# A change to a kernel

A Trainium2 kernel in raw Bass. Each change is traced through the code before it is run; then its result is given, and at the end why.

## The inputs

From the reference program:

~~~python
D_MODEL = 1024
BATCH = 1
SEQ = 512
DEPTH = 2
HEAD_DIM = 64
ROPE_THETA = 10000.0
Q_BLOCK = 128
A_HEADS = 8
A_KV_HEADS = 2
A_WINDOW = 128
B_HEADS = 4
IDX_HEADS = 4
IDX_DIM = 64
IDX_TOPK_MAX = 256
IDX_W_SCALE = (IDX_HEADS * IDX_DIM) ** -0.5
C_HEADS = 4
C_NOPE = 64
C_ROPE = 32
C_V = 64
C_Q_RANK = 256
C_KV_RANK = 128
A_Q = A_HEADS * HEAD_DIM
A_KV = A_KV_HEADS * HEAD_DIM
B_Q = B_HEADS * HEAD_DIM
B_KV = HEAD_DIM
IDX_Q = IDX_HEADS * IDX_DIM
IN_SPLITS = (A_Q, A_KV, A_KV, B_Q, B_KV, B_KV, IDX_Q, IDX_DIM, IDX_HEADS, C_Q_RANK, C_KV_RANK, C_ROPE)
IN_COLS = A_Q + 2 * A_KV + B_Q + 2 * B_KV + IDX_Q + IDX_DIM + IDX_HEADS + C_Q_RANK + C_KV_RANK + C_ROPE
MIX_WIDTH = A_HEADS * HEAD_DIM + B_HEADS * HEAD_DIM + C_HEADS * C_V
N_EXPERTS = 16
N_GROUPS = 4
EXPERTS_PER_GROUP = N_EXPERTS // N_GROUPS
TOP_K = 2
D_EXPERT = 256
DEEPNORM_ALPHA = (2 * DEPTH) ** 0.25
DEEPNORM_BETA = (8 * DEPTH) ** -0.25
LN_EPS = 1e-5
RMS_EPS = 1e-6
N_A_LAYERS = DEPTH // 2
def setup_inputs(seed=0):
    out = dict(first_inputs(seed))
    for name, value in second_inputs(seed + 1).items():
        if name != "x":
            out[name + "_2"] = value
    return out
def setup_inputs(seed=0):
    import zlib
    import numpy as np
    out = dict(_drawn_inputs(seed))
    spreads = {}
    factors = {'attn_sinks': 6.903, 'c_q_norm_g': 8.0, 'c_kv_norm_g': 8.0}
    for name, (base, spread) in spreads.items():
        noise = np.random.default_rng([zlib.crc32(name.encode()), seed]).standard_normal(out[name].shape)
        drawn = base * np.exp(spread * noise) if base else spread * noise
        out[name] = __import__('jax').numpy.asarray(drawn.astype(out[name].dtype))
    for name, factor in factors.items():
        out[name] = (out[name] * factor).astype(out[name].dtype)
    return out
~~~

## The kernel

This version passes the check below. Parts that the changes do not touch are left out, as marked.

~~~python
from contextlib import ExitStack
import numpy as np
import concourse.bass as bass
from concourse import mybir
F32, F32R, I32 = mybir.dt.float32, mybir.dt.float32r, mybir.dt.int32
ALU = mybir.AluOpType
ACT = mybir.ActivationFunctionType
AX = mybir.AxisListType
P, T, D, L = 128, 512, 1024, 2
KD = D // P
NT = T // P
HD = 64
ALPHA = float((2 * L) ** 0.25)
LN_EPS, RMS_EPS = 1e-5, 1e-6
TOPK = 128
E, TOKG = 16, 4
RING = 2
SLOT = 12 * P + 32
GK = 11
# ... lines 20 to 22 left out
J_ROPE, N_ROPE, J_UP, J_OUT, N_JOBS = 6, 11, 17, 18, 18 + 8
# ... lines 24 to 30 left out
C_IOTA, C_UPPER, C_ONES, C_COL = 0, SLOTS, SLOTS + P, SLOTS + 2 * P
C_THR, C_BASE, C_STEP, C_TILE = C_COL + NTILES, C_COL + NTILES + 3, C_COL + NTILES + 7, C_COL + NTILES + 11
C_COLS = C_TILE + 3
W_FULL, W_KR, W_VA, W_VB, W_UP, W_DOWN = KD * P, KD * 64, KD * P, KD * 68, 12 * P, GK * P
# ... lines 35 to 41 stand in the diff
def build_program(nc, a, out):
    keys_dram = [nc.dram_tensor(f"keys_scratch_{n}", (P, KD * T), F32R, kind="Internal").ap() for n in ("hi", "lo")]
    with ExitStack() as ctx:
        cursor = [(nc.sbuf_base + 63) // 64 * 64]
        def sb(name, shape, dt=F32):
            size = int(np.prod(shape[1:])) * 4
            t = nc.alloc_sbuf_tensor_at(name, shape, dt, offset=cursor[0])
            cursor[0] += (size + 31) // 32 * 32
            assert cursor[0] <= nc.sbuf_usable_end, name
            return t
        def flat(t):
            return t[:, :, :].rearrange("p k t -> p (k t)")
# ... lines 54 to 56 left out
        at_xs_hi = cursor[0]
        xs_hi = sb("xs_hi", [P, KD, T], F32R)
        at_xs_lo = cursor[0]
        xs_lo = sb("xs_lo", [P, KD, T], F32R)
        at_stage = cursor[0]
        stage = sb("w_stage", [P, RING, SLOT])
        at_w_hi = cursor[0]
        w_hi = sb("w_hi", [P, RING, SLOT], F32R)
        at_w_lo = cursor[0]
        w_lo = sb("w_lo", [P, RING, SLOT], F32R)
# ... lines 67 to 71 left out
        tmp = sb("tmp", [P, 2, T])
        at_rot = cursor[0]
# ... lines 74 to 80 left out
        tabs, tabc = sb("rope_tab", [P, 2, T]), sb("rope_tab_c", [P, T])
# ... lines 82 to 92 left out
        qc, kc, krope = sb("q_c", [P, 4, T]), sb("k_c", [P, 4, T]), sb("k_rope", [P, T])
        va, vb, vc = sb("v_a", [P, NT, P]), sb("v_b", [P, NT, 68]), sb("v_c", [P, NT, 256])
# ... lines 95 to 98 left out
        at_cfeat = region1 + N_ROPE * T * 4
        cursor[0] = at_cfeat
        rows_o = sb("rows_o", [P, 2, T])
        sums_a, nmax, sink_e, rinv = (sb(n, [P, 2, 8]) for n in ("prob_sums", "neg_max", "sink_exp", "inv_sums"))
        cursor[0] = region1
        y = sb("y", [P, KD, T])
        cursor[0] += 3 * 2048
        hh = sb("hidden", [P, T])
        cursor[0] = region1 + 18432
        sg = sb("silu", [P, T])
        cursor[0] = region1 + 28672
        region2 = cursor[0]
        hs_hi, hs_lo = sb("h_hi", [P, GK, T], F32R), sb("h_lo", [P, GK, T], F32R)
        cursor[0] = region1
        xg_hi, xg_lo = sb("x_slots_hi", [P, NTILES, D], F32R), sb("x_slots_lo", [P, NTILES, D], F32R)
        region_s = cursor[0]
        sel = sb("sel", [P, NT, SLOTS], F32R)
        cursor[0] = region_s
        selt = sb("sel_t", [P, NTILES, T], F32R)
        gu_stage = [sb("gate_up_stage1", [P, 4, 512])]
        dn_stage = [sb("down_stage0", [P, M_SLOT])]
# ... lines 120 to 126 stand in the diff
        gu_stage = [over(at_stage, "gate_up_stage0", [P, 4, 512])] + gu_stage
        dn_stage = dn_stage + [over(at_stage, "down_stage1", [P, M_SLOT], at=8192)]
        def staged(u):
# ... lines 130 to 135 stand in the diff
            return t[:, :].rearrange("p (c n) -> p c n", c=4)
        m_hi = [over(at_w_hi, f"moe_hi{i}", [P, M_SLOT], F32R, 4096 * i) for i in range(3)] + \
               [over(at_xs_hi, f"moe_hi{i}", [P, M_SLOT], F32R, 4096 * (i - 3)) for i in range(3, 6)]
        m_lo = [over(at_w_lo, f"moe_lo{i}", [P, M_SLOT], F32R, 4096 * i) for i in range(3)] + \
               [over(at_xs_lo, f"moe_lo{i}", [P, M_SLOT], F32R, 4096 * (i - 3)) for i in range(3, 6)]
        xt_hi, xt_lo = over(at_xs_hi, "x_rows_hi", [P, NT, D], F32R), over(at_xs_lo, "x_rows_lo", [P, NT, D], F32R)
        ht_hi, ht_lo = over(at_xs_hi, "h_turned_hi", [P, 2, 256], F32R, 12288), over(at_xs_lo, "h_turned_lo", [P, 2, 256], F32R, 12288)
        gt2 = over(at_sums, "gates_by_slot", [E, SLOTS])
        gates_t = over(at_rstd, "logits", [E, T])
        slot_row = over(at_rstd, "slot_row", [P, T])
        h_slot, sg_slot = over(at_tmp, "h_slot", [P, 2, 256]), over(at_rot, "silu_slot", [P, 2, 256])
        cursor[0] = region2
# ... lines 148 to 150 left out
        cursor[0] = region0
# ... lines 152 to 155 left out
        dprob_a, dprobt_a = sb("d_prob", [P, 3, 768]), sb("d_prob_t", [P, 768])
        dm_hi, dm_lo = sb("d_mix_hi", [P, 4, T], F32R), sb("d_mix_lo", [P, 4, T], F32R)
        region3 = cursor[0]
        ks_hi, ks_lo = sb("k_in_hi", [P, KD, T], F32R), sb("k_in_lo", [P, KD, T], F32R)
        cursor[0] = region3
# ... lines 161 to 166 stand in the diff
        FOUR_LO = [w2_lo[:, 0, :], w2_lo[:, 1, :], w_lo[:, 0, 0:W_FULL], w_lo[:, 1, 0:W_FULL]]
        FOUR_BANKS = (0, 1, 5, 6, 7, 4)
# ... lines 169 to 174 stand in the diff
        w_landed = [sem(f"w_landed{s}") for s in range(RING)]
        w_hi_done = sem("w_hi_done")
        w_split = sem("w_split")
        acc_full = sem("acc_full")
        acc_free = [sem(f"acc_free{b}") for b in range(RING)]
# ... lines 180 to 187 left out
        act_copied, heads_ready, qc_ready = sem("act_copied"), sem("heads_ready"), sem("qc_ready")
# ... lines 189 to 192 left out
        ix_full, ix_relu, ix_used = sem("ix_full"), sem("ix_relu"), sem("ix_used")
# ... lines 194 to 236 left out
        COPIES = 12
# ... lines 238 to 268 left out
        def by_class(t, ordered=False):
# ... lines 270 to 276 left out
        BA, UD = list(batches()), [list(units_d(e)) for e in range(2)]
        UN = [dict(un, B=B, last=i == len(ba["units"]) - 1) for B, ba in enumerate(BA) for i, un in enumerate(ba["units"])]
        LAST = [n for n, un in enumerate(UN) if un["last"]]
        IX = [(qt, h) for qt in range(1, NT) for h in range(4)]
# ... lines 281 to 295 left out
        def _(sp):
            def load(jp, s, n, src):
                sp.wait_ge(w_split, 2 * jp + s + 1)
                sp.dma_start(stage[:, s, 0:n], src).then_inc(w_landed[s], 16)
            for s in range(2):
                half = slice(s * KD // 2, (s + 1) * KD // 2)
# ... lines 302 to 308 stand in the diff
                sp.dma_start(dst, src).then_inc(const_landed, 16)
            for l in range(L):
                j = l * JL
                def first_weights(i):
                    kind, n = FIRST[i]
                    src = {"head": lambda: one(a["w_in"], l * 15 + 4 + n), "c": lambda: one(a["w_in"], l * 15 + n),
                           "va": lambda: one(a["w_in"], l * 15 + 3), "vb": lambda: one(a["w_vb"], l),
                           "kr": lambda: one(a["w_kr"], l), "up": lambda: one(a["w_up"], l)}[kind]()
                    load(j + i // 2, i % 2, F_SIZE[kind], src)
# ... lines 318 to 322 left out
                sp.dma_start(flat(lng), one(a["ln"], l)).then_inc(layer_landed, 16)
# ... lines 324 to 328 left out
                sp.wait_ge(w_split, RING + 2 * (j + JL))
# ... lines 330 to 337 left out
                def gate_up_weights(st, i):
                    if st > 0:
                        sp.wait_ge(gu_lo, l * 4 * STEPS + 4 * (st - 1) + 2 * i + 2)
                    src = a["w_gu"][bass.ds(group_of(st // 4) * 16 + (l * 64 + st % 4 * 4), 4), :, 512 * i:512 * i + 512]
                    sp.dma_start(gu_stage[i][:, :, :], src.rearrange("c p n -> p c n")).then_inc(gu_landed[i], 16)
                def down_weights(st, i):
                    if st > 0:
                        sp.wait_ge((dn_lo, dn_lo_pool)[i], l * STEPS + st)
                    src = a["w_dn"][bass.ds(group_of(st // 4) * 8 + (l * 32 + 4 * i), 4), :, 256 * (st % 4):256 * (st % 4) + 256]
                    sp.dma_start(staged(4 + i), src.rearrange("c p n -> p c n")).then_inc(dn_landed[i], 16)
# ... lines 348 to 365 left out
            for name in SECOND:
# ... lines 367 to 377 left out
                elif name == "pool":
# ... lines 379 to 381 left out
                    sp.dma_start(flat(cnt), a["p_cnt"]).then_inc(late_landed, 16)
# ... lines 383 to 406 left out
        def _(pool):
# ... lines 408 to 421 left out
            for l in range(L):
                ahead = 4 if l > 0 else 2
                pool.wait_ge(w_split, RING + 2 * l * JL + ahead)
# ... lines 425 to 432 stand in the diff
                        for h in range(4):
                            nc.gpsimd.tensor_copy(kc[64:96, h, :], krope[64:96, :]).then_inc(kr_copied, 1)
                        pool.drain()
                add_up(l * 16, x)
                hold(pool, w_split, RING + 2 * (l + 1) * JL)
# ... lines 438 to 443 left out
                for st in range(STEPS):
                    pool.wait_ge(dn_hi, 2 * (l * STEPS + st) + 2)
                    nc.gpsimd.tensor_tensor(m_lo[5][:, :], dn_stage[1][:, :], m_hi[5][:, :].bitcast(F32), ALU.subtract).then_inc(dn_lo_pool, 1)
# ... lines 447 to 453 left out
            for i, ms in enumerate(KEY_TILES):
                hold(pool, hk_split, ms[-1] + 1)
                for half, ahead, d in ((hs_hi, w2_hi, keys_dram[0]), (hs_lo, w2_lo, keys_dram[1])):
                    src = flat(ahead)[:, 0:3 * T] if i == 0 else flat(half)[:, (GK - KD + ms[0]) * T:(GK - KD + ms[-1] + 1) * T]
                    pool.dma_start(d[:, ms[0] * T:(ms[-1] + 1) * T], src).then_inc(hk_stored[i], 16)
# ... lines 459 to 462 left out
            for t, d in ((ks_hi, keys_dram[0]), (ks_lo, keys_dram[1])):
                pool.dma_start(flat(t), d).then_inc(hk_landed, 16)
            add_up(SQ["dilated"])
            hold(pool, place_free, L + 3)
            pool.dma_start(flat(mask_d), a["mask_d"]).then_inc(mask_landed, 16)
# ... lines 468 to 470 left out
        def _(pe):
            def three(o, lh, ll, rh, rl_, start, stop):
                pe.matmul(o, lh, rh, start=start, stop=False)
                pe.matmul(o, lh, rl_, start=False, stop=False)
                return pe.matmul(o, ll, rh, start=False, stop=stop)
            def begin(jp, s, ap, b):
                pe.wait_ge(w_split, 2 * jp + s + 1 + RING)
                pe.wait_ge(acc_free[b], ap + 1)
# ... lines 479 to 692 left out
            def moe(l, c):
# ... lines 694 to 778 left out
                def back(m, tiles):
# ... lines 780 to 785 left out
                    if NTILES - 1 in tiles:
                        last.then_inc(acc_full, 1)
                pe.wait_ge(selt_ready, (l + 1) * NTILES)
                pe.wait_ge(ys_split, (l + 1) * NTILES - 1)
                for m in range(KD):
                    pe.wait_ge(acc_free[m % 2], c + 17 + m // 2 + 1)
# ... lines 792 to 800 left out
            for l in range(L):
                j, c = l * JL, l * AL
                def index_scores(n):
                    qt, h = IX[n]
                    if n == 0:
                        pe.wait_ge(heads_ready, l * N_ROPE + 3)
                        pe.wait_ge(act_copied, l * COPIES + 1)
                    if n == 1 and l > 0:
                        pe.wait_ge(acc_free[0], c + 4)
                    if n >= 2:
                        pe.wait_ge(ix_relu, l * len(IX) + n - 1)
                    r = slice(64 * (h % 2), 64 * (h % 2) + 64)
# ... lines 813 to 819 left out
                for i in range(2 if l == 0 else 4, 17):
                    late = {2: 2, 3: 2}.get(i // 2, 0) if l > 0 else 0
                    job(j + i // 2, i % 2, c + i // 2 - late, i % 2, xs_hi, xs_lo, M={"kr": 64, "vb": 68}.get(FIRST[i][0], P),
# ... lines 823 to 829 stand in the diff
                        stats(l, [sum2, sum1])
                    if i == 12:
                        spread(3 * l, [RB, MB])
                    for n in range(12):
# ... lines 834 to 858 stand in the diff
                pe.wait_ge(heads_ready, l * N_ROPE + N_ROPE)
                pe.wait_ge(ix_relu, l * len(IX) + len(IX))
                pe.wait_ge(act_copied, l * COPIES + COPIES)
                pe.wait_ge(qc_ready, l * 4 + 4)
# ... lines 863 to 884 left out
                pe.wait_ge(acc_free[1], c + 17)
# ... lines 886 to 898 left out
                last.then_inc(acc_full, 1)
# ... lines 900 to 959 left out
            def dilated():
                j, c = JS["dilated"], AS["dilated"]
                def two_pairs(p2):
                    n_rope, n_unit, n_v = L * N_ROPE + p2 * 12, L * UNITS + p2 * 16, p2 * 6
                    for e in range(2):
# ... lines 965 to 967 left out
                        for i in range(6):
                            hi, lo = (xs_hi, xs_lo) if i < 3 else (ks_hi, ks_lo)
# ... lines 970 to 1005 left out
        def _(act):
            copy = lambda o, i: nc.scalar.activation(o, i, ACT.Copy)
            def split(jp, s, n, free_at=None):
                act.wait_ge(w_landed[s], 16 * jp + 16)
                if free_at is not None:
                    act.wait_ge(acc_full, free_at)
                copy(w_hi[:, s, 0:n], stage[:, s, 0:n]).then_inc(w_hi_done, 1)
# ... lines 1013 to 1020 left out
            def take_x(name):
                for m in range(KD):
                    act.wait_ge(x_new, X_NEW[name] + m + 1)
                    t, hi = x[:, m, :], xs_hi[:, m, :]
                    if name == "dilated":
                        t, hi = by_class(t), by_class(hi, True)
# ... lines 1027 to 1051 left out
            def attend(l):
# ... lines 1053 to 1067 left out
                for n in range(N + 6):
# ... lines 1069 to 1076 left out
                    if n - 4 in LAST:
                        B = LAST.index(n - 4)
# ... lines 1079 to 1155 left out
            def moe(l):
                gu0, st0 = l * 4 * STEPS, l * STEPS
                def hi(st, u):
# ... lines 1159 to 1172 left out
                copy(g_hi[:, :], rt[:, 0, :]).then_inc(g_hi_done, 1)
                by_tile = lambda ap: ap.rearrange("p (a n) -> p a n", n=P)
                for k in range(KD):
                    b, at = 4 * (k % 2), slice(k * P, k * P + P)
                    act.wait_ge(xg_full, 4 * (l * KD + k) + 1)
                    copy(xg_hi[:, 0:NT, at], by_tile(ps[:, b, :])).then_inc(xg_by_act, 1)
                    act.wait_ge(xg_full, 4 * (l * KD + k) + 4)
                    copy(xg_lo[:, NT:NTILES, at], by_tile(ps[:, b + 3, 0:SLOTS - T])).then_inc(xg_by_act, 1)
# ... lines 1181 to 1183 left out
                copy(gt2[:, T:SLOTS], ps[0:E, 1, 0:SLOTS - T]).then_inc(gt_copied, 1)
                act.wait_ge(row_full, l + 1)
                copy(slot_row[:, :], ps[:, 3, :]).then_inc(row_copied, 1)
# ... lines 1187 to 1191 left out
                for st in range(STEPS):
                    act.wait_ge(ht_full, st0 + st + 1)
                    copy(ht_hi[:, st % 2, :], ps[:, 2 + st % 2, 0:256]).then_inc(ht_hi_done, 1)
                    if st + 2 < STEPS:
                        hi(st + 2, 0)
                        hi(st + 2, 1)
                    if st + 2 < STEPS:
                        hi(st + 2, 2)
                        hi(st + 2, 3)
                    if st + 1 < STEPS:
                        silu(st + 1)
                        hi(st + 1, 4)
                        hi(st + 1, 5)
                    if st % 4 == 3:
# ... lines 1206 to 1208 left out
                        copy(xg_hi[:, tile, :], ps[:, b:b + 2, :].rearrange("p b t -> p (b t)")).then_inc(ys_hi_done, 1)
            for m in range(KD):
                if m % 4 == 0:
                    act.wait_ge(x_landed[m // 4], 16)
# ... lines 1213 to 1219 stand in the diff
                act.preload_act_table(ACT.Exp)
                def index_relu(n):
                    qt, h = IX[n]
                    act.wait_ge(ix_full, l * len(IX) + n + 1)
                    if n >= 2:
                        act.wait_ge(ix_used, l * len(IX) + n - 1)
                    nc.scalar.activation(rl[:, n % 2, 0:(qt + 1) * P], ps[:, 6 + n % 2, 0:(qt + 1) * P], ACT.Relu,
                                         scale=1.0 / 16).then_inc(ix_relu, 1)
                for i in range(17):
                    kind, n = FIRST[i]
                    bank = FOUR_BANKS[i] if l > 0 and i < 6 else i % 2
                    if l > 0 and i == 0:
                        for q in (2, 3):
# ... lines 1233 to 1242 stand in the diff
                        rotate(2 * c + i, i % 2, bank)
                    elif kind == "c":
                        act.wait_ge(acc_full, 2 * c + i + 1)
                        copy(cfeat[:, n, :], ps[:, bank, :]).then_inc(c_copied, 1)
                        act.drain().then_inc(acc_free[i % 2], 1)
                    elif kind in ("va", "vb"):
                        N = P if kind == "va" else 68
                        act.wait_ge(acc_full, 2 * c + i + 1)
                        copy(rot[0:N, i % 2, :], ps[0:N, bank, :]).then_inc(v_evacuated, 1)
                        act.drain().then_inc(acc_free[i % 2], 1)
                    for at, m, N, o, turned in ((4, 0, 68, vb, 6), (9, 1, P, va, 5)):
                        if i == at:
                            act.wait_ge(v_turned, 2 * l + m + 1)
                            copy(flat(o), ps[:, turned, 0:NT * N]).then_inc(act_copied, 1)
# ... lines 1257 to 1277 stand in the diff
                for m in range(KD):
                    if m < 6:
                        split(j + 10 + m // 2, m % 2, W_FULL, 2 * (c + 12) + m + 2)
                    act.wait_ge(acc_free[1 - m % 2], c + 14 + (m + 1) // 2)
                    square(l * 16 + m, m % 2, x[:, m:m + 1, :])
                layer_norm(2 * l + 1, 0)
                act.wait_ge(acc_full, 2 * c + 34)
                copy(gates_t[:, :], ps[0:E, 1, :]).then_inc(logits_copied, 1)
                act.drain().then_inc(acc_free[1], 1)
                act.wait_ge(logits_full, l + 1)
                nc.scalar.activation(rt[:, 1, :], ps[:, STAT, 0:NT * E], ACT.Tanh, scale=0.5).then_inc(r_tanh, 1)
                rows_high(l, 0)
                moe(l)
                for m in range(KD):
                    if m < 4:
                        split_first(j + JL, m, AHEAD[l][m])
                    act.wait_ge(acc_free[m % 2], c + 17 + m // 2 + 2)
# ... lines 1295 to 1299 left out
            def dense(name, after):
# ... lines 1301 to 1308 left out
                for g in range(2):
                    jg, c_g, n_g = j + 15 * g, c + 15 * g, 22 * n + GK * g
                    i0 = 2 - 2 * g
                    if name == "ffn2" and g == 0:
                        for ms in KEY_TILES:
                            silu_pair(jg + i0, c_g + i0, n_g + i0, W_FULL, W_FULL)
                            for m in ms:
                                act.wait_ge(hk_ready, m + 1)
                                copy(by_class(key_place(m)[0], True), by_class(y[:, m, :])).then_inc(hk_hi_done, 1)
# ... lines 1318 to 1382 left out
        def _(v):
            V = nc.vector
            tt, ts, stt = V.tensor_tensor, V.tensor_scalar, V.scalar_tensor_tensor
            def split(jp, s, n):
                v.wait_ge(w_hi_done, 2 * jp + s + 1)
                tt(w_lo[:, s, 0:n], stage[:, s, 0:n], w_hi[:, s, 0:n].bitcast(F32), ALU.subtract).then_inc(w_split, 1)
# ... lines 1389 to 1434 left out
            def low_part(name, m):
                v.wait_ge(xs_hi_done, 8 * FILL[name] + m + 1)
                t, hi, lo = x[:, m, :], xs_hi[:, m, :].bitcast(F32), xs_lo[:, m, :]
                if name == "dilated":
                    t, hi, lo = by_class(t), by_class(hi, True), by_class(lo, True)
                stt(lo, t, ngain[:, GAIN[name], m:m + 1], hi, ALU.mult, ALU.subtract).then_inc(xs_ready, 1)
            def attention_norm(n, f, n0):
# ... lines 1442 to 1450 left out
                for i in range(KD + 3):
# ... lines 1452 to 1456 left out
                    if i >= 3:
                        v.wait_ge(xs_hi_done, 8 * f + i - 2)
                        tt(xs_lo[:, i - 3, :], x[:, i - 3, :], xs_hi[:, i - 3, :].bitcast(F32), ALU.subtract).then_inc(xs_ready, 1)
            def layer_norm(n, f, src, n0, last=False):
# ... lines 1461 to 1467 left out
                for i in range(KD + lag):
                    if i < KD:
                        tt(norm_tile(i), src[:, i, :], ps[:, RB, :], ALU.mult).then_inc(tile_ready, 1)
                    if 1 <= i < KD - 1:
                        tt(src[:, i + 1, :], src[:, i + 1, :], ps[:, MB, :], ALU.add)
                    if i >= lag:
# ... lines 1474 to 1476 left out
                        else:
                            v.wait_ge(xs_hi_done, 8 * f + m + 1)
                            tt(xs_lo[:, m, :], x[:, m, :], xs_hi[:, m, :].bitcast(F32), ALU.subtract).then_inc(xs_ready, 1)
                    v.drain()
            def rope(a2, r, b, dst, cos, sin, bank=None):
                bank = b if bank is None else bank
                v.wait_ge(acc_full, a2 + 1)
                v.wait_ge(rot_ready, r + 1)
                tt(dst, ps[:, bank:bank + 1, :], cos, ALU.mult)
                tt(tmp[:, b:b + 1, :], rot[:, b:b + 1, :], sin, ALU.mult).then_inc(acc_free[b], 1)
                v.drain()
                tt(dst, dst, tmp[:, b:b + 1, :], ALU.add).then_inc(heads_ready, 1)
            def top_round(work):
                v.drain()
                V.max(max8[:, :], work)
                v.drain()
# ... lines 1493 to 1499 stand in the diff
                    ts(work, work, TAKEN * 0.99, MASKED, ALU.is_gt, ALU.mult)
                def mask_scores(n):
                    un = UN[n]
# ... lines 1503 to 1509 left out
                    if un["last"] and BA[un["B"]]["sinks"]:
                        s_ = un["B"] % 2
                        v.drain()
                        tt(sink_e[:, s_, :], nmax[:, s_, :], nsink[:, :], ALU.subtract).then_inc(sink_in, 1)
                def normalise(B):
                    ba, s_ = BA[B], B % 2
                    nh = len(ba["units"])
                    v.wait_ge(p_exp, c0 + LAST[B] + 1)
                    total = sums_a[:, s_, 0:nh]
                    if ba["sinks"]:
                        v.wait_ge(sink_done, l * NT + B + 1)
                        tt(total, total, sink_e[:, s_, :], ALU.add)
# ... lines 1522 to 1528 left out
                    if ba["sinks"]:
                        o, src = (ap.rearrange("p (t h d) -> p t h d", t=4, h=2) for ap in (rows_o[:, s_, :], ps[:, 6 + s_, :]))
                        r = r.rearrange("p (h t) -> p t h", h=2).unsqueeze(3).to_broadcast([P, 4, 2, 64])
                    else:
                        o, src = (ap[:, 0:256].rearrange("p (h d) -> p h d", h=4) for ap in (rows_o[:, s_, :], ps[:, 6 + s_, :]))
                        r = r.unsqueeze(2).to_broadcast([P, 4, 64])
                    tt(o, src, r, ALU.mult).then_inc(rows_ready, 1)
                def low(B):
# ... lines 1537 to 1540 left out
                    tt(xs_lo[:, at[0], at[1]], ps[:, 6 + B % 2, 0:nt * P].rearrange("p (a n) -> p a n", n=P),
                       xs_hi[:, at[0], at[1]].bitcast(F32), ALU.subtract).then_inc(ot_split, 1)
# ... lines 1543 to 1715 left out
            def experts(l):
                gu0, st0 = l * 4 * STEPS, l * STEPS
                gate = rt[:, 4, 0:4 * NTILES]
                def lo(st, u):
# ... lines 1720 to 1749 left out
                for st in range(STEPS):
# ... lines 1751 to 1766 left out
                    if st % 4 == 3:
# ... lines 1768 to 1770 left out
                        tt(xg_lo[:, tile, :], ps[:, b:b + 2, :].rearrange("p b t -> p (b t)"), xg_hi[:, tile, :].bitcast(F32),
                           ALU.subtract).then_inc(ys_split, 1)
            def scale_gate(ap, bank=0):
                v.wait_ge(acc_full, 2 * ap + 1)
                tt(tmp[:, 0, :], ps[:, bank, :], rstd[:, :], ALU.mult).then_inc(acc_free[0], 1)
                v.drain().then_inc(gate_scaled, 1)
            def hidden(ap, n, k, bank=1):
                v.drain()
                v.wait_ge(acc_full, 2 * ap + 2)
                tt(hh[:, :], ps[:, bank, :], rstd[:, :], ALU.mult).then_inc(acc_free[1], 1)
# ... lines 1781 to 1787 left out
                tt(hs_lo[:, bass.ds(k, 1), :], h3, hs_hi[:, bass.ds(k, 1), :].bitcast(F32), ALU.subtract).then_inc(h_ready, 1)
            v.sem_inc(w_split, RING)
            for b in range(RING):
                v.sem_inc(acc_free[b], 1)
            v.sem_inc(place_free, 1)
            v.sem_inc(sq_used, 2)
            v.sem_inc(tile_ready, KD)
            for m in range(KD):
                v.wait_ge(xs_hi_done, m + 1)
# ... lines 1797 to 1803 stand in the diff
                ts(ngain[:, GAIN[name], :], ngain[:, GAIN[name], :], 0.5, None, ALU.mult)
            for l in range(L):
                j, c = l * JL, l * AL
# ... lines 1807 to 1811 left out
                cos, sin = tabs[:, 0:1, :], tabs[:, 1:2, :]
                def index_sum(n):
                    qt, h = IX[n]
                    work, src, wcol = maskb[:, qt, 0:(qt + 1) * P], rl[:, n % 2, 0:(qt + 1) * P], vb[:, qt, 64 + h:65 + h]
                    if n == 0:
                        v.wait_ge(act_copied, l * COPIES + 1)
                        V.tensor_copy(maskb[:, 0, 0:P], mask_c[:, 3 * P:T])
                    v.drain()
                    v.wait_ge(ix_relu, l * len(IX) + n + 1)
                    if h == 0:
                        ts(work, src, wcol, None, ALU.mult).then_inc(ix_used, 1)
                    else:
                        stt(work, src, wcol, work, ALU.mult, ALU.add).then_inc(ix_used, 1)
                    if h == 3:
                        v.drain()
                        stt(work, mask_c[:, (3 - qt) * P:T], CAUSAL / MASKED, work, ALU.mult, ALU.add)
                rounds = [maskb[:, qt, 0:(qt + 1) * P] for qt in range(1, NT) for i in range(TOPK // 8)]
# ... lines 1829 to 1837 stand in the diff
                        rope(2 * c + i, l * N_ROPE + n_rope, i % 2, heads[:, n:n + 1, :], cos, sin,
                             FOUR_BANKS[i] if l > 0 and i < 6 else None)
                        n_rope += 1
                    elif kind == "c":
# ... lines 1842 to 1845 left out
                            tt(sum2[:, :], sum2[:, :], sq[:, 0, :], ALU.add)
                        if n == 2:
                            v.drain().then_inc(stat_in, 1)
# ... lines 1849 to 1855 stand in the diff
                        if 5 + n // 2 == i:
                            index_sum(n)
                    if i == 13:
                        v.wait_ge(rb_full, 3 * l + 1)
# ... lines 1860 to 1862 left out
                    if i == 14:
                        for n in range(3):
                            v.wait_ge(c_hi_done, 3 * l + n + 1)
                            tt(cs_lo[:, n, :], cfeat[:, n, :], cs_hi[:, n, :].bitcast(F32), ALU.subtract).then_inc(c_ready, 1)
# ... lines 1867 to 1880 stand in the diff
                    if m < 6:
                        split(j + 10 + m // 2, m % 2, W_FULL)
                    v.wait_ge(acc_full, 2 * (c + 12) + m + 2)
                    b = 1 - m % 2
                    stt(x[:, m, :], x[:, m, :], ALPHA, ps[:, b, :], ALU.mult, ALU.add).then_inc(acc_free[b], 1)
# ... lines 1886 to 1891 left out
                for m in range(KD):
                    if m < 4:
                        split_first(j + JL, m, AHEAD[l][m])
                    v.wait_ge(acc_full, 2 * c + 34 + m + 1)
                    stt(x[:, m, :], x[:, m, :], ALPHA, ps[:, m % 2, :], ALU.mult, ALU.add).then_inc(acc_free[m % 2], 1)
                layer_norm(3 * l + 2, 2 * l + 2, x, l * 16 + 8, l == L - 1)
                v.drain().then_inc(place_free, 1)
            def statistics(name):
                def second_weights():
                    for s in range(2):
                        split(JS[name] + (1 if name in PAIRED else 2), s, W_FULL)
# ... lines 1903 to 1905 left out
            def residual(name, t, after):
# ... lines 1907 to 1909 left out
                def added(m):
                    tt(x[:, m, :], x[:, m, :], tmp[:, m % 2, :], ALU.add).then_inc(x_new if after else y_final, 1)
# ... lines 1912 to 2010 left out
            def keys_input(ms):
                for m in ms:
                    stt(y[:, m, :], x[:, m, :], ngain[:, GAIN["keys"], m:m + 1], rstd[:, :], ALU.mult, ALU.mult).then_inc(hk_ready, 1)
                for m in ms:
                    v.wait_ge(hk_hi_done, m + 1)
                    hi, lo = key_place(m)
# ... lines 2017 to 2027 left out
            for m in range(KD):
# ... lines 2029 to 2036 left out
                src = u0
                for i in range(g + 1):
                    dst = uw[:, i % 2, :]
                    v.drain()
                    tt(dst[:, 16:16 + T], src[:, 16:16 + T], src[:, 16 - (1 << i):16 + T - (1 << i)], ALU.add)
                    src = dst
# ... lines 2043 to 2097 left out
def first_constants():
# ... lines 2099 to 2102 left out
    tab = np.stack([np.cos(ang), np.sin(ang) * sign], axis=1)
    angc = rope_rows(row % 16, 32, pos)
    signc = np.where(row % 32 < 16, -1.0, 1.0).astype(np.float32)[:, None]
    tabc = np.where((row % 64 < 32)[:, None], np.cos(angc), np.sin(angc) * signc)
# ... lines 2107 to 2126 left out
    return dict(tab=f(tab).reshape(P, -1), tabc=f(tabc), mask_a=f(mask_a), mask_c=f(mask_c), tri=f(tri),
                ident=np.eye(P, dtype=np.float32), mask_d=f(mask_d).reshape(P, -1), dcol=f(dcol), p_cnt=f(cnt))
# ... lines 2129 to 2191 left out
~~~

## The check

Each version is built for the chip and then run in the instruction-level simulator with its race detector on. The run must end, and the outputs must be finite and agree with the reference within bounds. A version can fail by a data race, a semaphore race, a deadlock, NaN or inf, wrong values, a read of memory that it has not written, or a refusal by the build. The simulator fills memory that was never written with NaN and refuses most reads of bytes that still belong to an earlier tile.

## Change 1, to the kernel above

~~~diff
--- before.py
+++ after.py
@@ -35,7 +35,7 @@
 FIRST = [("head", 8), ("head", 9), ("head", 10), ("vb", 0), ("c", 0), ("c", 1), ("c", 2), ("kr", 0), ("va", 0), ("head", 4),
          ("head", 0), ("head", 1), ("head", 2), ("head", 3), ("head", 5), ("head", 6), ("head", 7), ("up", 0)]
 F_SIZE = {"head": W_FULL, "c": W_FULL, "va": W_FULL, "vb": W_VB, "kr": W_KR, "up": W_UP}
-ROUNDS_EARLY = {6: 2, 7: 3, 8: 3, 9: 2, 10: 1, 11: 1, 12: 2, 13: 2, 14: 2, 15: 1, 16: 1}
+ROUNDS_EARLY = {6: 2, 7: 3, 8: 3, 9: 2, 10: 1, 11: 1, 12: 2, 13: 2}
 BATCHES = 12
 TWO_PI = (6.28125, 0.0019350051879882812, 3.019916050561733e-07)
 PI_BELOW = 3.1415925
@@ -120,7 +120,7 @@
         rt, pairs = sb("router_work", [P, 8, 64]), sb("router_pairs", [P, 2, 256])
         dc = sb("dispatch_consts", [P, C_COLS])
         gid = sb("group_of_tile", [P, 4], I32)
-        g_hi, g_lo = sb("gates_hi", [P, NT * E], F32R), sb("gates_lo", [P, NT * E], F32R)
+        sinc = sb("rope_sin_c", [P, T])
         def over(t, name, shape, dt=F32, at=0):
             cursor[0] = t + at
             return sb(name, shape, dt)
@@ -130,6 +130,17 @@
             if u < 4:
                 return gu_stage[u // 2][:, :, 256 * (u % 2):256 * (u % 2) + 256]
             return dn_stage[u - 4][:, :].rearrange("p (c n) -> p c n", c=4)
+        def up_pieces(t, regrouped):
+            t = t[:, 1, :]
+            if regrouped:
+                wide = t[:, 0:4 * P].rearrange("p (s k h n) -> p s h k n", s=2, k=2, h=4)
+                narrow = t[:, 4 * P:8 * P].rearrange("p (g k h n) -> p g h k n", g=2, k=2, h=2)
+                pieces = [wide[:, i] for i in range(2)] + [narrow[:, i] for i in range(2)]
+            else:
+                heads_of = t[:, 0:8 * P].rearrange("p (h k n) -> p h k n", h=4, k=2)
+                pieces = [heads_of[:, :, :, 64 + 32 * i:96 + 32 * i] for i in range(2)] + \
+                         [heads_of[:, 2 * i:2 * i + 2, :, 0:64] for i in range(2)]
+            return pieces + [t[:, 8 * P:W_UP]]
         def gate_or_up(st, i):
             return ps[:, st % 2, :].rearrange("p (f g n) -> p f g n", f=2, g=2)[:, :, i, :]
         def parts(t):
@@ -161,6 +172,7 @@
         yd = sb("y_dilated", [P, KD, T])
         w2_hi, w2_lo = sb("w_ahead_hi", [P, 2, W_FULL], F32R), sb("w_ahead_lo", [P, 2, W_FULL], F32R)
         dprobt_b = sb("d_prob_t1", [P, 768])
+        g_hi, g_lo = (over(at_rot, f"gates_{n}", [P, NT * E], F32R, at) for n, at in (("hi", 2048), ("lo", 2304)))
         dprob = [dprob_a[:, i, :] for i in range(3)] + [over(at_sums, "d_prob3", [P, 768], at=4096)[:, :]]
         dprobt = [dprobt_a[:, :], dprobt_b[:, :], over(at_tmp, "d_prob_t2", [P, 768])[:, :], over(at_rot, "d_prob_t3", [P, 768])[:, :]]
         FOUR_HI = [w2_hi[:, 0, :], w2_hi[:, 1, :], w_hi[:, 0, 0:W_FULL], w_hi[:, 1, 0:W_FULL]]
@@ -169,6 +181,7 @@
         AHEAD = [[F_SIZE[FIRST[q][0]] for q in range(4)], [W_FULL] * 4]
         ps = ctx.enter_context(nc.psum_tensor("ps", [P, 8, T], F32))
         STAT, RB, MB, CENTRE = 2, 3, 4, 0
+        UP_BANKS = (5, 6, 7, 3, 4, 1, 0, 5)
         sem = lambda name: ctx.enter_context(nc.semaphore(name))
         const_landed, layer_landed, late_landed = sem("const_landed"), sem("layer_landed"), sem("late_landed")
         mask_landed = sem("mask_landed")
@@ -302,7 +315,7 @@
                 sp.dma_start(x[:, half, :].rearrange("p k t -> p (k t)"),
                              a["xT"][:, half.start * T:half.stop * T]).then_inc(x_landed[s], 16)
                 load(0, s, W_FULL, a["w_in"][4 + FIRST[s][1]])
-            for dst, src in ((flat(tabs), a["tab"]), (tabc[:, :], a["tabc"]),
+            for dst, src in ((flat(tabs), a["tab"]), *((t[32 * q:32 * q + 32, :], a["tabc"][r:r + 32, :]) for t, r in ((tabc, 0), (sinc, 32)) for q in range(4)),
                              (mask_a[:, :], a["mask_a"]), (mask_c[:, :], a["mask_c"]), (tri[:, :], a["tri"]),
                              (ident[:, :], a["ident"]), (wr[:, :], a["w_router"]),
                              (rbias[:, :].rearrange("p (a n) -> p a n", a=1), a["rbias"].partition_broadcast(P)), (flat(ngain), a["ngain"])):
@@ -425,8 +438,13 @@
                 for i in range(ahead, 18):
                     jp, s_, n = l * JL + i // 2, i % 2, F_SIZE[FIRST[i][0]]
                     pool.wait_ge(w_hi_done, 2 * jp + s_ + 1)
-                    nc.gpsimd.tensor_tensor(w_lo[:, s_, 0:n], stage[:, s_, 0:n], w_hi[:, s_, 0:n].bitcast(F32), ALU.subtract)\
-                        .then_inc(w_split, 1)
+                    if i < 17:
+                        nc.gpsimd.tensor_tensor(w_lo[:, s_, 0:n], stage[:, s_, 0:n], w_hi[:, s_, 0:n].bitcast(F32), ALU.subtract)\
+                            .then_inc(w_split, 1)
+                    else:
+                        for to, of, high in zip(up_pieces(w_lo, True), up_pieces(stage, False), up_pieces(w_hi, True)):
+                            last = nc.gpsimd.tensor_tensor(to, of, high.bitcast(F32), ALU.subtract)
+                        last.then_inc(w_split, 1)
                     if i == 11:
                         hold(pool, kr_ready, l + 1)
                         pool.drain()
@@ -823,7 +841,7 @@
                         bank=FOUR_BANKS[i] if l > 0 and i < 6 else None)
                     if i == 4:
                         if l == 0:
-                            pe.wait_ge(const_landed, 144)
+                            pe.wait_ge(const_landed, 256)
                         turn(2 * l, 1, 68, 6)
                     if i == 9:
                         turn(2 * l + 1, 0, P, 5)
@@ -834,25 +852,30 @@
                         if 5 + n // 2 == i:
                             index_scores(n)
                 pe.wait_ge(w_split, 2 * (j + 8) + 2 + RING)
+                pe.wait_ge(ix_relu, l * len(IX) + len(IX))
+                pe.wait_ge(act_copied, l * COPIES + 2)
                 for i in range(4):
-                    pe.wait_ge(acc_free[(i + 1) % 2], c + 8 + (i + 1) // 2 + 1)
                     for k in range(2):
                         if i == 0:
                             pe.wait_ge(c_ready, l * 3 + k + 1)
                         m = i * 2 * P + k * P
-                        last = three(ps[:, (i + 1) % 2, :], w_hi[:, 1, m:m + P], w_lo[:, 1, m:m + P],
+                        last = three(ps[:, UP_BANKS[i], :], w_hi[:, 1, m:m + P], w_lo[:, 1, m:m + P],
                                      cs_hi[:, k, :], cs_lo[:, k, :], k == 0, k == 1)
                     last.then_inc(acc_full, 1)
                 pe.wait_ge(c_ready, l * 3 + 3)
                 for i in range(2):
-                    pe.wait_ge(acc_free[(i + 1) % 2], c + 10 + (i + 1) // 2 + 1)
+                    if i == 1:
+                        pe.wait_ge(heads_ready, l * N_ROPE + N_ROPE - 1)
                     m = 8 * P + i * P
-                    three(ps[:, (i + 1) % 2, :], w_hi[:, 1, m:m + P], w_lo[:, 1, m:m + P],
+                    three(ps[:, UP_BANKS[4 + i], :], w_hi[:, 1, m:m + P], w_lo[:, 1, m:m + P],
                           cs_hi[:, 2, :], cs_lo[:, 2, :], True, True).then_inc(acc_full, 1)
                 for i in range(2):
-                    pe.wait_ge(acc_free[(i + 1) % 2], c + 11 + (i + 1) // 2 + 1)
+                    if i == 0:
+                        pe.wait_ge(heads_ready, l * N_ROPE + N_ROPE)
+                    else:
+                        pe.wait_ge(qc_ready, l * 4 + 1)
                     for t in (2 * i, 2 * i + 1):
-                        last = three(ps[:, (i + 1) % 2, 256 * (t % 2):256 * (t % 2) + 256],
+                        last = three(ps[:, UP_BANKS[6 + i], 256 * (t % 2):256 * (t % 2) + 256],
                                      cs_hi[:, 2, t * P:t * P + P], cs_lo[:, 2, t * P:t * P + P],
                                      w_hi[:, 1, 10 * P:12 * P], w_lo[:, 1, 10 * P:12 * P], True, True)
                     last.then_inc(acc_full, 1)
@@ -1213,7 +1236,7 @@
                 copy(xs_hi[:, m, :], x[:, m, :]).then_inc(xs_hi_done, 1)
                 if m % 4 == 3:
                     split(0, m // 4, W_FULL)
-            act.wait_ge(const_landed, 144)
+            act.wait_ge(const_landed, 256)
             copy(wr_hi[:, :], wr[:, :]).then_inc(wr_hi_done, 1)
             for l in range(L):
                 j, c = l * JL, l * AL
@@ -1233,10 +1256,14 @@
                             split(j + 2, q % 2, F_SIZE[FIRST[q + 2][0]], 2 * c + q + 1)
                     if l > 0 and i < 4:
                         pass
-                    elif i + 2 < 18:
+                    elif i == 15:
+                        act.wait_ge(w_landed[1], 16 * (j + 8) + 16)
+                        act.wait_ge(acc_full, 2 * c + 16)
+                        for to, of in zip(up_pieces(w_hi, True), up_pieces(stage, False)):
+                            last = copy(to, of)
+                        last.then_inc(w_hi_done, 1)
+                    elif i < 15:
                         split(j + (i + 2) // 2, i % 2, F_SIZE[FIRST[i + 2][0]], 2 * c + i + 1)
-                    else:
-                        split(j + 9, 0, W_FULL, 2 * c + 17)
                     if l > 0 and i in (2, 3):
                         act.wait_ge(acc_free[i % 2], c + 2)
                     if kind == "head":
@@ -1257,21 +1284,21 @@
                     for n in range(12):
                         if 5 + n // 2 == i:
                             index_relu(n)
-                    if i == 13:
+                    if i == 14:
                         for n in range(3):
                             act.wait_ge(c_tile, 3 * l + n + 1)
                             copy(cs_hi[:, n, :], cfeat[:, n, :]).then_inc(c_hi_done, 1)
                 for i in range(4):
-                    act.wait_ge(acc_full, 2 * c + 18 + i)
-                    copy(qc[0:64, i, :], ps[0:64, (i + 1) % 2, :]).then_inc(act_copied, 1)
-                for i in range(2):
-                    act.wait_ge(acc_full, 2 * c + 22 + i)
-                    copy(kc[0:64, 2 * i, :], ps[0:64, (i + 1) % 2, :]).then_inc(act_copied, 1)
-                    copy(kc[0:64, 2 * i + 1, :], ps[64:128, (i + 1) % 2, :]).then_inc(act_copied, 1)
+                    to, h, bank = (qc, kc)[i // 2], 2 * (i % 2), UP_BANKS[2 + i]
+                    if i == 2:
+                        split(j + 9, 0, W_FULL, 2 * c + 17)
+                    act.wait_ge(acc_full, 2 * c + 20 + i)
+                    copy(to[0:64, h, :], ps[0:64, bank, :]).then_inc(act_copied, 1)
+                    copy(to[0:64, h + 1, :], ps[64:128, bank, :]).then_inc(act_copied, 1)
                     act.drain().then_inc(acc_free[(i + 1) % 2], 1)
                 for i in range(2):
                     act.wait_ge(acc_full, 2 * c + 24 + i)
-                    copy(vc[:, 2 * i:2 * i + 2, :].rearrange("p a b -> p (a b)"), ps[:, (i + 1) % 2, :]).then_inc(act_copied, 1)
+                    copy(vc[:, 2 * i:2 * i + 2, :].rearrange("p a b -> p (a b)"), ps[:, UP_BANKS[6 + i], :]).then_inc(act_copied, 1)
                     act.drain().then_inc(acc_free[(i + 1) % 2], 1)
                 split(j + 9, 1, W_FULL, 2 * c + 25)
                 attend(l)
@@ -1493,7 +1520,7 @@
                 V.match_replace(work, max8[:, :], work, TAKEN)
             def attend(l, rounds):
                 c0, N = l * UNITS, len(UN)
-                ROUND_UNITS = [n for n in range(32) if n % 16 in (0, 2, 4, 6, 8, 10, 12)] + list(range(32, 48, 2)) + [48, 50, 52, 53, 54, 56]
+                ROUND_UNITS = [n for n in range(32) if n % 2 == 0] + list(range(32, 48, 2)) + [48, 50, 52, 53, 54, 56]
                 assert len(ROUND_UNITS) == len(rounds)
                 def causal_top(qt):
                     work = maskb[:, qt, 0:(qt + 1) * P]
@@ -1797,7 +1824,7 @@
                 tt(xs_lo[:, m, :], x[:, m, :], xs_hi[:, m, :].bitcast(F32), ALU.subtract).then_inc(xs_ready, 1)
                 if m % 4 == 3:
                     split(0, m // 4, W_FULL)
-            v.wait_ge(const_landed, 144)
+            v.wait_ge(const_landed, 256)
             v.wait_ge(wr_hi_done, 1)
             tt(wr_lo[:, :], wr[:, :], wr_hi[:, :].bitcast(F32), ALU.subtract).then_inc(wr_ready, 1)
             for name in ("ffn0_out", "ffn1_out", "ffn2_out", "ffn3_out"):
@@ -1829,9 +1856,6 @@
                 early, n_rope = 0, 0
                 for i in range(17):
                     kind, n = FIRST[i]
-                    if i == 16:
-                        v.wait_ge(w_split, RING + 2 * (j + 9))
-                        split(j + 9, 0, W_FULL)
                     if i == 11:
                         norm_columns(3 * l, "c", l)
                     if kind == "head":
@@ -1849,7 +1873,7 @@
                     elif kind == "kr":
                         v.wait_ge(acc_full, 2 * c + i + 1)
                         tt(krope[64:96, :], ps[0:32, 1, :], tabc[0:32, :], ALU.mult)
-                        tt(tmp[64:96, 1, :], ps[32:64, 1, :], tabc[32:64, :], ALU.mult).then_inc(acc_free[1], 1)
+                        tt(tmp[64:96, 1, :], ps[32:64, 1, :], sinc[32:64, :], ALU.mult).then_inc(acc_free[1], 1)
                         v.drain()
                         tt(krope[64:96, :], krope[64:96, :], tmp[64:96, 1, :], ALU.add).then_inc(kr_ready, 1)
                     for n in range(12):
@@ -1867,14 +1891,19 @@
                     for _ in range(ROUNDS_EARLY.get(i, 0)):
                         top_round(rounds[early])
                         early += 1
-                for i in range(4):
-                    b = (i + 1) % 2
+                v.drain()
+                for i, (t, b) in enumerate(((tabc, 1), (sinc, 0))):
                     v.wait_ge(acc_full, 2 * c + 18 + i)
-                    v.wait_ge(act_copied, l * COPIES + 3 + i)
-                    tt(qc[64:96, i, :], ps[64:96, b, :], tabc[64:96, :], ALU.mult)
-                    tt(tmp[64:96, b, :], ps[96:128, b, :], tabc[96:128, :], ALU.mult).then_inc(acc_free[b], 1)
-                    v.drain()
-                    tt(qc[64:96, i, :], qc[64:96, i, :], tmp[64:96, b, :], ALU.add).then_inc(qc_ready, 1)
+                    tt(tmp[:, i, :], ps[:, UP_BANKS[i], :], t[:, :], ALU.mult).then_inc(acc_free[b], 1)
+                v.drain()
+                for h in range(4):
+                    r = slice(32 * h, 32 * h + 32)
+                    tt(qc[64:96, h, :], tmp[r, 0, :], tmp[r, 1, :], ALU.add).then_inc(qc_ready, 1)
+                v.wait_ge(w_split, RING + 2 * (j + 9))
+                split(j + 9, 0, W_FULL)
+                for _ in range(2):
+                    top_round(rounds[early])
+                    early += 1
                 split(j + 9, 1, W_FULL)
                 attend(l, rounds[early:])
                 for m in range(KD):
~~~

### Trace

1. Hunks in order.
- `ROUNDS_EARLY` loses keys 14 to 16.
- `sinc` [P,T] takes the place of `g_hi, g_lo`.
- `up_pieces` is added, giving views of slot 1.
- `g_hi, g_lo` are overlaid on `rot` at bytes 2048 and 2304.
- `UP_BANKS` is added.
- SP: `tabc` and `sinc` are loaded by eight DMAs.
- Pool: job 17 is split in five pieces.
- PE: the wait becomes 256; the up block gets new banks and waits.
- ACT: the wait becomes 256; there is a regrouped copy at i=15; `cs_hi` moves to i=14; qc/kc copies come in pairs; the j+9 split moves.
- DVE: `ROUND_UNITS`, the wait of 256, the moved split, `kr` with `sinc`, and a new q rope.

2. Does 256 match? Before: tabs, tabc, mask_a, mask_c, tri, ident, wr, rbias, ngain = 9 × 16 = 144. Now 1 + 8 + 7 = 16 DMAs, 256. All three printed waits moved.

3. Are the table rows right? `tabc` gets source rows 0:32 in each quadrant (row % 64 < 32, cosine). `sinc` gets rows 32:64, the signed sine. The sign uses row % 32 and the angle row % 16, so old rows 96:128 equal rows 32:64. `kr` reads `tabc[0:32]` and `sinc[32:64]`, both with the old values.

4. Is `sinc` overwritten while live? It must survive from the start until layer 1. It starts where `gates_hi` did, after `group_of_tile`, beyond xg, selt, the stage tiles, rt, pairs and dc, so no MoE tile before it reaches it. The tiles from region2 (lines 148 to 150) and the base of region3, hence `w_ahead_hi/lo`, are left out. The printed lines show no overlap. The total space cannot be formed either; growth there is 2048 − 512 = 1536 bytes.

5. Do the gates on `rot` collide? `rot` is indexed `[.., i % 2, :]` with T columns, 4096 bytes. `silu_slot` takes 2 × 256 × 4 = 2048, bytes 0 to 2047. `gates_hi` takes 64 × 4 = 256 at 2048 and `gates_lo` takes 2304 to 2559. Among the `rot` writers are the rotations and V copies, in the projection phase. ACT writes `g_hi` after the tanh, well after DVE's last read of `rot`, which `heads_ready` and the attention chain order before it. Layer 1's first rotation needs layer 0's MoE output. No collision is visible.

6. Is the regrouping right? Old head h, half k starts at 256h + 128k: columns 0:64 nope, 64:96 rope, 96:128 swapped. `wide` is (s k h n), 2×2×4×32 = 512 columns. For s=0, k=1 PE reads m = 128..255, the rope columns of four heads with the second k. `narrow` is (g k h n), 2×2×2×64 = 512 columns; i=2 reads m = 512, heads 0 and 1. The piece shapes agree: (h,k,n) = (4,2,32) and (2,2,64). The last piece is 8P:12P. Three free dimensions fit the three 3-D patterns that the Trainium skill gives for a two-tensor instruction on VectorE in its page on DVE scalar operands; for GpSimd it shows four-dimensional reads. All operands are SBUF, legal for Pool.

7. Does one increment cover five writes? ACT's queue is strict FIFO. On Pool the Trainium skill's GPSIMD page says that cores run ahead of one another, but an instruction's completion needs all eight, and each core works its own 16 partitions in sequence. The last piece's completion therefore follows each core's earlier pieces, and the pieces do not read one another. `w_split` gets one increment as before, so SP's reload of stage slot 1 at 2(j+9)+2 is still met only by it.

8. Is each PSUM bank free? Order: 5, 6, 7, 3, then 4, 1, then 0, 5.
- Bank 5 was read for `va`; `act_copied >= 12l + 2` covers `vb` and `va`.
- Banks 6 and 7 held index scores; `ix_relu` at its 12th of the layer closes them.
- Banks 3 and 4 held RB and MB, read by DVE at i=13; `c_ready` comes from DVE's i=14, and PE waits for it before the first up matmul.
- Bank 1 was job 15. The heads sit at 0,1,2,9..16, eleven in all; job 15 is the tenth, matching `N_ROPE - 1`. `heads_ready` follows `rot_ready`, so ACT's read is past too.
- Bank 0 was job 16, the eleventh.
- Bank 5's reuse waits `qc_ready >= 4l + 1`, after both products and a drain.

9. Do ACT and DVE meet in one bank now that DVE's `act_copied` wait is gone? DVE reads 5 and 6; ACT reads 7, 3, 4, 1, 0, then 5 only after `acc_full` 2c+25, itself after `qc_ready`. Disjoint in time or bank.

10. Counts. `acc_full`: 17 + 4 + 2 + 2 = 25; ACT waits 20..23 for q and k and 24, 25 for V. `act_copied`: 2 + 8 + 2 = 12. `acc_free`: DVE 1 each, ACT 2 each, V 1 each, so 4 per semaphore as before. DVE and ACT increments are no longer mutually ordered. Could a wait fall between? After the projections `acc_free[1]` is at c+9 and after the up block c+13. No printed wait lies between, and PE requires `act_copied` 12l+12 and `qc_ready` 4l+4 next; later waits are c+13 or more.

11. New q rope: `tmp[:, i, :]` is written after a drain, drained, then each `tmp[r]` pair starts in one quadrant, avoiding the two-quadrant VectorE hazard. Output `qc[64:96, h]` is disjoint from ACT's `qc[0:64]`. Head h sits at rows 32h.

12. Cycle? ACT i=14 rotates before waiting `c_tile`, which DVE gives at i=13. ACT's split(j+9,0) comes after two q copies and needs 2c+17. PE's bank 1 and bank 0 waits need only earlier ropes. DVE finishes `qc_ready` before waiting on `w_hi_done` for j+9. Pool's job 17 depends on ACT i=15. No cycle. `w_lo` slot 0 is overwritten only after job 16 through that same wait.

13. Rounds: early 2+3+3+2+1+1+2+2 = 16, plus 2 = 18; units 16 + 8 + 6 = 30; total 48, so the assertion holds. The first 16 are qt=1, complete at i=6; rounds 16 and 17 use qt=2, summed by i=8. qt=2 ends at unit 26 instead of 24, qt=3 still at 56. The call points of `causal_top` are left out; skipping units 14 and 30 before does not show a mask taken by 26.

14. Weighing: every printed count, bank and view closes. The riskiest new access is the write of bank 5 for the second V half, closed by `pe.wait_ge(qc_ready, l * 4 + 1)`. The remaining uncertainty is the placement of `sinc`. The forecast is a pass.

Verdict before the run: it passes the check (chance of passing: 77 in 100).

### Result

The version passed the check. It also gave the right result on a Trainium2 chip.

## Why change 1 passed

A near version failed with a semaphore race:

~~~text
SemaphoreRace: Activation (I-14635) increments semaphore 110:acc_free1 from 10 to 11 and is not ordered after PE (I-3266)'s wait for it >= 9, which can be met by DVE (I-19095) (incremented it to 9) and also by this update: on hardware the wait may pass after either.
~~~

From that version to this one:

~~~diff
--- before.py
+++ after.py
@@ -121,5 +121,5 @@
         dc = sb("dispatch_consts", [P, C_COLS])
         gid = sb("group_of_tile", [P, 4], I32)
-        g_hi, g_lo = sb("gates_hi", [P, NT * E], F32R), sb("gates_lo", [P, NT * E], F32R)
+        sinc = sb("rope_sin_c", [P, T])
         def over(t, name, shape, dt=F32, at=0):
             cursor[0] = t + at
@@ -172,7 +172,6 @@
         yd = sb("y_dilated", [P, KD, T])
         w2_hi, w2_lo = sb("w_ahead_hi", [P, 2, W_FULL], F32R), sb("w_ahead_lo", [P, 2, W_FULL], F32R)
-        at_tail = cursor[0]
         dprobt_b = sb("d_prob_t1", [P, 768])
-        sinc = over(at_tail, "rope_sin_c", [P, T])
+        g_hi, g_lo = (over(at_rot, f"gates_{n}", [P, NT * E], F32R, at) for n, at in (("hi", 2048), ("lo", 2304)))
         dprob = [dprob_a[:, i, :] for i in range(3)] + [over(at_sums, "d_prob3", [P, 768], at=4096)[:, :]]
         dprobt = [dprobt_a[:, :], dprobt_b[:, :], over(at_tmp, "d_prob_t2", [P, 768])[:, :], over(at_rot, "d_prob_t3", [P, 768])[:, :]]
@@ -867,5 +866,5 @@
                 for i in range(2):
                     if i == 1:
-                        pe.wait_ge(acc_free[1], c + 9)
+                        pe.wait_ge(heads_ready, l * N_ROPE + N_ROPE - 1)
                     m = 8 * P + i * P
                     three(ps[:, UP_BANKS[4 + i], :], w_hi[:, 1, m:m + P], w_lo[:, 1, m:m + P],
@@ -873,5 +872,5 @@
                 for i in range(2):
                     if i == 0:
-                        pe.wait_ge(acc_free[0], c + 10)
+                        pe.wait_ge(heads_ready, l * N_ROPE + N_ROPE)
                     else:
                         pe.wait_ge(qc_ready, l * 4 + 1)
~~~

The place most easily broken is the handover of banks 1 and 0 to the up block. After the change, ACT and DVE both increment `acc_free` there without mutual order.

PE may write bank 1 (`UP_BANKS[5]`) only after DVE has read job 15 from it. In the near version PE waited `acc_free[1], c + 9`. Job 15's rope brings that semaphore to c+9, which is 9 in layer 0, the value in the message. When PE reaches this wait it has issued the four q groups and the first k group, so ACT may already run `act.drain().then_inc(acc_free[(i + 1) % 2], 1)`. The message names that increment, from 10 to 11, as one that can also meet the wait. The count then no longer says whose read ended.

The passing version waits `heads_ready, l * N_ROPE + N_ROPE - 1`. The printed increment of `heads_ready` is DVE's last add in `rope`, after a drain behind the PSUM read, so only the tenth rope meets it. Bank 0 had the same form with `acc_free[0], c + 10` and now waits for the eleventh. Bank 5's second use waits `qc_ready`, whose printed increments are DVE's. The race is of the kind that the message reports: an increment that the wait did not count is ordered neither after the wait nor after the increments that it counted. The near diff also moves `sinc` and the gates; its message does not concern them.

The trace in hindsight. The forecast was right. Step 8 decided it: it tied bank 1 to the tenth head and bank 0 to the eleventh through `heads_ready`. Step 10 saw that the `acc_free` increments had lost their mutual order and looked for a wait between c+9 and c+13.

A slip, in step 12: "after two q copies". The split at `i == 2` follows two trips of two copies, so four q copies; the absence of a cycle stands.

Steps 4, 12 and 13 rested partly on left-out lines: the base of region3 and the space total, the `c_tile` increments, and the call points of `causal_top`. The pass settles these for the simulator: placement, space, progress and mask timing hold. The separate chip run gave the right result.

To carry over. When a change lets two engines increment one bank-release semaphore without order between them, check each wait on it for an increment of the other engine that can also meet it, and see whether the wait is on a semaphore that only the releasing reader increments.
